# Starting credits on the recycled-buffer semaphores of the expert-scoring and gate stages, with the first trips of two Activation loops peeled

A Trainium2 kernel in raw Bass, reviewed for correctness before it was run.

## The reference

~~~python
import jax, jax.numpy as jnp
from jax import lax
import numpy as np
D_MODEL = 1024
BATCH = 1
SEQ = 512
DEPTH = 1
CONV_GROUPS = 8
ATTN_HEADS = 8
HEAD_DIM = D_MODEL // (CONV_GROUPS + ATTN_HEADS)
CONV_WIDTH = CONV_GROUPS * HEAD_DIM
ATTN_WIDTH = ATTN_HEADS * HEAD_DIM
MIX_WIDTH = CONV_WIDTH + ATTN_WIDTH
IN_WIDTH = 3 * CONV_WIDTH + 3 * ATTN_WIDTH
CONV_K = 3
MOBA_BLOCK = 256
MOBA_TOPK = 3
ATTN_Q_CHUNK = 64
PEER_HEADS = 8
PEER_NKEYS = 128
PEER_N_EXPERTS = PEER_NKEYS * PEER_NKEYS
PEER_DKEY = 256
PEER_TOPK = 16
PEER_TOKEN_CHUNK = 128
NORM_EPS = 1e-6
NEG_INF = -1e30
kernel_name = "hybrid_conv_moba_peer_block"
def rms_norm(x, gain):
    xf = x.astype(jnp.float32)
    y = xf * lax.rsqrt(jnp.mean(xf * xf, axis=-1, keepdims=True) + NORM_EPS)
    return (y * gain.astype(jnp.float32)).astype(x.dtype)
def group_rms_norm(y, gain):
    shp = y.shape
    yg = y.reshape(shp[:-1] + (shp[-1] // HEAD_DIM, HEAD_DIM)).astype(jnp.float32)
    yg = yg * lax.rsqrt(jnp.mean(yg * yg, axis=-1, keepdims=True) + NORM_EPS)
    return (yg.reshape(shp) * gain.astype(jnp.float32)).astype(y.dtype)
def causal_depthwise_conv(u, w):
    C = u.shape[-1]
    rhs = w[:, None, :].astype(u.dtype)
    return lax.conv_general_dilated(u, rhs, window_strides=(1,), padding=[(CONV_K - 1, 0)],
                                    dimension_numbers=("NWC", "WIO", "NWC"),
                                    feature_group_count=C)
def gather_blocks(blocks, idx):
    return jax.vmap(jax.vmap(lambda t, i: t[i]))(blocks, idx)
def moba_attention(q, k, v):
    B, S, H, dh = q.shape
    nb = -(-S // MOBA_BLOCK)
    pad = nb * MOBA_BLOCK - S
    scale = dh ** -0.5
    qh = q.transpose(0, 2, 1, 3)
    kh = jnp.pad(k.transpose(0, 2, 1, 3), ((0, 0), (0, 0), (0, pad), (0, 0)))
    vh = jnp.pad(v.transpose(0, 2, 1, 3), ((0, 0), (0, 0), (0, pad), (0, 0)))
    kb = kh.reshape(B, H, nb, MOBA_BLOCK, dh)
    vb = vh.reshape(B, H, nb, MOBA_BLOCK, dh)
    qblk = jnp.arange(S) // MOBA_BLOCK
    n_sel = min(MOBA_TOPK, nb - 1)
    nc = S // ATTN_Q_CHUNK
    q_c = qh.reshape(B, H, nc, ATTN_Q_CHUNK, dh).transpose(2, 0, 1, 3, 4)
    xs = (jnp.arange(nc), q_c)
    if n_sel > 0:
        kmean = jnp.mean(kb.astype(jnp.float32), axis=3)
        gate = jnp.einsum("bhsd,bhnd->bhsn", qh.astype(jnp.float32), kmean)
        past = jnp.arange(nb)[None, :] < qblk[:, None]
        gate = jnp.where(past, gate, NEG_INF)
        _, sel = lax.top_k(gate, n_sel)
        valid = sel < qblk[:, None]
        sel_c = sel.reshape(B, H, nc, ATTN_Q_CHUNK, n_sel).transpose(2, 0, 1, 3, 4)
        valid_c = valid.reshape(B, H, nc, ATTN_Q_CHUNK, n_sel).transpose(2, 0, 1, 3, 4)
        xs = xs + (sel_c, valid_c)
    def chunk(args):
        ci, qc = args[0], args[1]
        q0 = ci * ATTN_Q_CHUNK
        blk = q0 // MOBA_BLOCK
        k_own = lax.dynamic_index_in_dim(kb, blk, axis=2, keepdims=False)
        v_own = lax.dynamic_index_in_dim(vb, blk, axis=2, keepdims=False)
        qpos = q0 + jnp.arange(ATTN_Q_CHUNK)
        kpos = blk * MOBA_BLOCK + jnp.arange(MOBA_BLOCK)
        own_mask = kpos[None, :] <= qpos[:, None]
        s_own = jnp.einsum("bhqd,bhkd->bhqk", qc, k_own,
                           preferred_element_type=jnp.float32) * scale
        s_own = jnp.where(own_mask, s_own, NEG_INF)
        if n_sel == 0:
            p_own = jax.nn.softmax(s_own, axis=-1).astype(v_own.dtype)
            return jnp.einsum("bhqk,bhkd->bhqd", p_own, v_own)
        selc, validc = args[2], args[3]
        k_sel = gather_blocks(kb, selc)
        v_sel = gather_blocks(vb, selc)
        s_sel = jnp.einsum("bhqd,bhqnkd->bhqnk", qc, k_sel,
                           preferred_element_type=jnp.float32) * scale
        s_sel = jnp.where(validc[..., None], s_sel, NEG_INF)
        n_past = n_sel * MOBA_BLOCK
        s_all = jnp.concatenate([s_sel.reshape(s_sel.shape[:3] + (n_past,)), s_own], axis=-1)
        p = jax.nn.softmax(s_all, axis=-1).astype(v_own.dtype)
        p_sel = p[..., :n_past].reshape(s_sel.shape)
        p_own = p[..., n_past:]
        return (jnp.einsum("bhqnk,bhqnkd->bhqd", p_sel, v_sel)
                + jnp.einsum("bhqk,bhkd->bhqd", p_own, v_own))
    out = lax.map(chunk, xs)
    return out.transpose(1, 0, 3, 2, 4).reshape(B, S, H * dh)
def hybrid_mixer(h, w_in, conv_w, group_gain, w_out):
    B, S, _ = h.shape
    p = h @ w_in
    cuts = [CONV_WIDTH, 2 * CONV_WIDTH, 3 * CONV_WIDTH,
            3 * CONV_WIDTH + ATTN_WIDTH, 3 * CONV_WIDTH + 2 * ATTN_WIDTH]
    gb, gc, hx, q, k, v = jnp.split(p, cuts, axis=-1)
    y_conv = gb * causal_depthwise_conv(gc * hx, conv_w)
    shp = (B, S, ATTN_HEADS, HEAD_DIM)
    y_attn = moba_attention(q.reshape(shp), k.reshape(shp), v.reshape(shp))
    y = group_rms_norm(jnp.concatenate([y_conv, y_attn], axis=-1), group_gain)
    return y @ w_out
def peer_ffn(h, w_pq, sub_keys, u, v):
    B, S, D = h.shape
    T = B * S
    ht = h.reshape(T, D)
    q = (ht @ w_pq).reshape(T, PEER_HEADS, 2, PEER_DKEY // 2)
    s = jnp.einsum("thpd,hpnd->thpn", q, sub_keys,
                   preferred_element_type=jnp.float32)
    s1, i1 = lax.top_k(s[:, :, 0], PEER_TOPK)
    s2, i2 = lax.top_k(s[:, :, 1], PEER_TOPK)
    cand_s = (s1[..., :, None] + s2[..., None, :]).reshape(T, PEER_HEADS, PEER_TOPK * PEER_TOPK)
    cand_i = (i1[..., :, None] * PEER_NKEYS + i2[..., None, :]).reshape(T, PEER_HEADS, PEER_TOPK * PEER_TOPK)
    top_s, pos = lax.top_k(cand_s, PEER_TOPK)
    eidx = jnp.take_along_axis(cand_i, pos, axis=-1)
    g = jax.nn.softmax(top_s, axis=-1)
    nc = T // PEER_TOKEN_CHUNK
    def chunk(args):
        xc, ec, gcw = args
        a = jnp.einsum("td,thkd->thk", xc, u[ec])
        w = (gcw * jax.nn.gelu(a.astype(jnp.float32))).astype(xc.dtype)
        return jnp.einsum("thk,thkd->td", w, v[ec])
    y = lax.map(chunk, (ht.reshape(nc, PEER_TOKEN_CHUNK, D),
                        eidx.reshape(nc, PEER_TOKEN_CHUNK, PEER_HEADS, PEER_TOPK),
                        g.reshape(nc, PEER_TOKEN_CHUNK, PEER_HEADS, PEER_TOPK)))
    return y.reshape(B, S, D)
def setup_inputs(seed: int = 0) -> dict:
    key = jax.random.key(seed)
    ks = jax.random.split(key, 16)
    D = D_MODEL
    def nrm(k, shape, scale):
        return jax.random.normal(k, shape, jnp.float32) * scale
    return {
        "x": nrm(ks[0], (BATCH, SEQ, D), 1.0),
        "c": nrm(ks[1], (BATCH, D), 1.0),
        "ada_w": nrm(ks[2], (DEPTH, D, 6 * D), 0.5 * D ** -0.5),
        "ada_b": nrm(ks[3], (DEPTH, 6 * D), 0.02),
        "mix_pre_gain": 1.0 + nrm(ks[4], (DEPTH, D), 0.02),
        "mix_post_gain": 1.0 + nrm(ks[5], (DEPTH, D), 0.02),
        "w_in": nrm(ks[6], (DEPTH, D, IN_WIDTH), D ** -0.5),
        "conv_w": nrm(ks[7], (DEPTH, CONV_K, CONV_WIDTH), CONV_K ** -0.5),
        "group_gain": 1.0 + nrm(ks[8], (DEPTH, MIX_WIDTH), 0.02),
        "w_out": nrm(ks[9], (DEPTH, MIX_WIDTH, D), MIX_WIDTH ** -0.5),
        "ffn_pre_gain": 1.0 + nrm(ks[10], (DEPTH, D), 0.02),
        "ffn_post_gain": 1.0 + nrm(ks[11], (DEPTH, D), 0.02),
        "peer_wq": nrm(ks[12], (DEPTH, D, PEER_HEADS * PEER_DKEY), D ** -0.5),
        "peer_keys": nrm(ks[13], (DEPTH, PEER_HEADS, 2, PEER_NKEYS, PEER_DKEY // 2), (PEER_DKEY // 2) ** -0.5),
        "peer_u": nrm(ks[14], (DEPTH, PEER_N_EXPERTS, D), D ** -0.5),
        "peer_v": nrm(ks[15], (DEPTH, PEER_N_EXPERTS, D), D ** -0.5),
    }
def reference(x, c, ada_w, ada_b, mix_pre_gain, mix_post_gain, w_in, conv_w, group_gain, w_out,
              ffn_pre_gain, ffn_post_gain, peer_wq, peer_keys, peer_u, peer_v):
    for l in range(DEPTH):
        mod = (jax.nn.silu(c) @ ada_w[l] + ada_b[l])[:, None, :]
        sh1, sc1, g1, sh2, sc2, g2 = jnp.split(mod, 6, axis=-1)
        h = rms_norm(x, mix_pre_gain[l]) * (1.0 + sc1) + sh1
        y = hybrid_mixer(h, w_in[l], conv_w[l], group_gain[l], w_out[l])
        x = x + g1 * rms_norm(y, mix_post_gain[l])
        h = rms_norm(x, ffn_pre_gain[l]) * (1.0 + sc2) + sh2
        y = peer_ffn(h, peer_wq[l], peer_keys[l], peer_u[l], peer_v[l])
        x = x + g2 * rms_norm(y, ffn_post_gain[l])
    return x
_drawn_inputs = setup_inputs
def setup_inputs(seed=0):
    import zlib
    import numpy as np
    out = dict(_drawn_inputs(seed))
    spreads = {}
    factors = {}
    for name, (base, spread) in spreads.items():
        noise = np.random.default_rng([zlib.crc32(name.encode()), seed]).standard_normal(out[name].shape)
        drawn = base * np.exp(spread * noise) if base else spread * noise
        out[name] = __import__('jax').numpy.asarray(drawn.astype(out[name].dtype))
    for name, factor in factors.items():
        out[name] = (out[name] * factor).astype(out[name].dtype)
    return out
~~~

## The kernel before

This version passed the check below.

Parts that the change does not touch are left out, as marked.

~~~python
from contextlib import ExitStack
import numpy as np
import concourse.bass as bass
from concourse import mybir
from concourse.alu_op_type import AluOpType as ALU
ACT = mybir.ActivationFunctionType
F32 = mybir.dt.float32
F16 = mybir.dt.float16
BF16 = mybir.dt.bfloat16
U32 = mybir.dt.uint32
AX = mybir.AxisListType
P = 128
D = 1024
T = 512
KC = D // P
TT = T // P
HD = 64
NCONV = 4
NHEAD = 8
PH = 8
NK = 128
K16 = 16
NE = NK
EPS = 1e-6
NEG = -1e30
W_SCALE = 256.0
G_SCALE = 64.0
UNSCALE = 1.0 / W_SCALE
Y_UNSCALE = 1.0 / (W_SCALE * G_SCALE)
PG1, PG1P, PGG, PG2, PG2P, PC_, PB, PCW = 0, 8, 16, 24, 32, 40, 48, 96
NPAR = 96 + 3 * NCONV
SH1, SC1, GT1, SH2, SC2, GT2 = (8 * j for j in range(6))
WIN_ORDER = list(range(12, 24)) + list(range(4, 12)) + list(range(0, 4))
PAIRS = [("ada", 2 * j) for j in range(8)]
# ... lines 35 to 41 left out
SLOTS = 4
RING = 4
SPLIT0 = {"win": 0, "wout": 24, "wq": 32, "u": 48, "v": 48 + NE}
PAIR_AT = {p: n for n, p in enumerate(PAIRS)}
ADA_SEEN = {}
# ... lines 47 to 51 left out
UNITS = TT * PH
GTOK = 8
GCH = T // GTOK
G0 = UNITS + 8
GBLK = 64
# ... lines 57 to 69 left out
def build(nc, xT, par, ada, win, wout, wq, keys, u, v, out):
    a_dram = nc.dram_tensor("act_spill", (NE, P, T), F32, kind="Internal").ap()
    g_dram = nc.dram_tensor("gate_spill", (T // GBLK, P, NK, GBLK), F32, kind="Internal").ap()
    with ExitStack() as ctx:
        def sb(name, shape, dt=F32):
            return ctx.enter_context(nc.sbuf_tensor(name, shape, dt))
        def sem(name):
            return ctx.enter_context(nc.semaphore(name))
        bank = [ctx.enter_context(nc.psum_tensor(f"bank{b}", [P, 512], F32)) for b in range(8)]
# ... lines 79 to 194 left out
        s_pq = sem("peer_q_ready")
        s_ps = [sem(f"peer_scores_ready{j}") for j in range(2)]
        s_psr = [sem(f"peer_scores_read{j}") for j in range(2)]
        s_rank = sem("rank_ready")
        s_oh = sem("onehot_index_ready")
# ... lines 200 to 207 left out
        s_ohb = sem("oh_b_ready")
        s_oha = [sem(f"oh_a_ready{j}") for j in range(2)]
        s_gb = [sem(f"gate_bank_ready{j}") for j in range(2)]
        s_gev = [sem(f"gates_evacuated{j}") for j in range(2)]
        s_gout = [sem(f"gates_out{j}") for j in range(2)]
        s_gelu = sem("gelu_ready")
        s_aout = [sem(f"act_out{j}") for j in range(4)]
        s_agin = [sem(f"act_gate_in{j}") for j in range(4)]
        s_w32 = sem("weighted_ready")
        s_whi = sem("weighted_hi_ready")
        s_wlo = sem("weighted_lo_ready")
        s_ysum = sem("y_summed")
        s_fin0 = sem("y_first_evacuated")
        s_fin = sem("y_odd_evacuated")
        s_fin2 = sem("out_ready")
        s_out = sem("out_stored")
        s_dve = sem("dve_chain")
        s_act = sem("act_chain")
        s_apart = sem("waits_apart")
        block = ctx.enter_context(nc.Block())
        def apart(eng):
            eng.sem_inc(s_apart, 1)
        def landed(eng, kind, i):
            p = PAIR_AT[(kind, i - i % 2)]
            eng.wait_ge(s_stage[p % SLOTS], 16 * (p // SLOTS + 1))
            return stage[:, p % SLOTS, i % 2, :]
        def landed8(eng, pair0, it, j):
            eng.wait_ge(s_stage[j // 2 % SLOTS], it * 16 + 16 * (pair0 // SLOTS + j // 8 + 1))
            return stage[:, j // 2 % SLOTS, j % 2, :]
        @block.sync
        def _(sp):
            sp.dma_start(par_sb[:, :], par).then_inc(s_par, 16)
            sp.dma_start(x_sb[:, :, :], xT).then_inc(s_x, 16)
            src = {"ada": ada, "win": win, "wout": wout}
            def load_pair(slot, chunks):
                sp.dma_start(stage[:, slot, :, :], chunks.rearrange("n p f -> p n f")).then_inc(s_stage[slot], 16)
            def freed(p):
                kind, i = PAIRS[p]
                if kind == "ada":
                    sp.wait_ge(s_ada, ADA_SEEN[p])
                else:
                    sp.wait_ge(s_lo, SPLIT0[kind] + i + 2)
            for p, (kind, i) in enumerate(PAIRS):
                if p >= SLOTS:
                    freed(p - SLOTS)
                j = WIN_ORDER[i] if kind == "win" else i
                load_pair(p % SLOTS, src[kind][j:j + 2])
                if p == 20:
                    sp.dma_start(keys_sb[:, :, :], keys).then_inc(s_keys, 16)
            for s in range(SLOTS):
                freed(WQ_PAIR0 - SLOTS + s)
                load_pair(s, wq[2 * s:2 * s + 2])
            def load_next(w, row, s0, s):
                sp.wait_ge(s_lo, s0 + 2 * s + 2)
                load_pair(s, w[bass.ds(row + 2 * s, 2)])
            for s in range(SLOTS):
# ... lines 264 to 266 left out
            def spill_a(c, j):
                sp.wait_ge(s_gelu, c + 1)
                sp.dma_start(a_dram[bass.ds(c, 1)].rearrange("n p t -> p (n t)"),
                             a_out[:, j, :]).then_inc(s_aout[j], 16)
            def group(it, after, row):
                for half in range(2):
                    for s in (2 * half, 2 * half + 1):
                        load_next(after, row, it * 8 + SPLIT0["u"], s)
                    for j in range(4):
                        spill_a(it * 8 + 4 * half + j, j)
            def store_gates(blk, b):
                for r in range(2):
                    sp.wait_ge(s_gev[r], blk * 8 + 8)
                sp.dma_start(g_dram[bass.ds(blk, 1)].rearrange("n p i t -> p (n i t)"),
                             gate_buf[:, b, :, :].rearrange("p i t -> p (i t)")).then_inc(s_gout[b], 16)
            with sp.Fori(0, G0 // 8) as it:
                group(it, u, it * 8 + 8)
            with sp.Fori(0, T // GBLK // 2) as it:
                for b in range(2):
                    group(it * 2 + (G0 // 8 + b), u, it * 16 + (G0 + 8 * b + 8))
                    store_gates(it * 2 + b, b)
            with sp.Fori((G0 + GCH) // 8, NE // 8 - 1) as it:
                group(it, u, it * 8 + 8)
            group(NE // 8 - 1, v, 0)
            for j in range(4):
                sp.wait_ge(s_aout[j], 16 * (NE // 4))
            for b in range(2):
                sp.wait_ge(s_gout[b], 16 * (T // GBLK // 2))
            def load_ag(c, j):
                sp.dma_start(a_in[:, j, :], a_dram[bass.ds(c, 1)].rearrange("n p t -> p (n t)")
                             ).then_inc(s_agin[j], 16)
                sp.dma_start(g_in[:, j, :].rearrange("p (b t) -> p b t", b=T // GBLK),
                             g_dram[:, :, bass.ds(c, 1), :].rearrange("b p i t -> p b (i t)")
                             ).then_inc(s_agin[j], 16)
            def v_group(it, last):
                for half in range(2):
                    if not last:
                        for s in (2 * half, 2 * half + 1):
                            load_next(v, it * 8 + 8, it * 8 + SPLIT0["v"], s)
                    if not (last and half):
                        for j in range(4):
                            sp.wait_ge(s_w32, it * 8 + 4 * half + j + 1)
                            load_ag(it * 8 + 4 * half + 4 + j, j)
            for j in range(4):
                load_ag(j, j)
            with sp.Fori(0, NE // 8 - 1) as it:
                v_group(it, False)
            v_group(NE // 8 - 1, True)
            for kc in range(KC):
                sp.wait_ge(s_fin2, kc + 1)
                sp.dma_start(out[:, kc, :], y_f[:, kc, :]).then_inc(s_out, 16)
            sp.wait_ge(s_out, 16 * KC)
        @block.gpsimd
        def _(pool):
# ... lines 321 to 325 left out
            ch.link(pool.memset(group_ones[:, :], 0.0))
            ch.link(pool.memset(eps_sb[:, :], EPS))
            ch.link(pool.memset(group_ones[0:HD, 0:HD], 1.0))
            ch.link(pool.memset(group_ones[HD:P, HD:P], 1.0))
            ch.link(pool.affine_select(out=ident[:, :], in_=ident[:, :], compare_op=ALU.not_equal, fill=1.0,
                                       base=0, pattern=[[-1, P]], channel_multiplier=1))
            ch.link(pool.affine_select(out=mask_bf[:, :], in_=mask_bf[:, :], compare_op=ALU.is_ge, fill=NEG,
                                       base=0, pattern=[[-1, P]], channel_multiplier=1))
            ch.link(pool.tensor_copy(ident_bf[:, :], ident[:, :]))
            ch.link(pool.iota(iota_f[:, :], pattern=[[1, P]], base=0, channel_multiplier=0,
                              allow_small_or_imprecise_dtypes=True))
            ch.link(pool.iota(iota16[:, :], pattern=[[1, K16]], base=0, channel_multiplier=0,
                              allow_small_or_imprecise_dtypes=True))
            pool.memset(conv_in[:, :, 0:2], 0.0).then_inc(s_const, 1)
            for part, tiles in ((0, 0), (1, 24), (2, 32)):
                if tiles:
                    pool.wait_ge(s_tile, tiles)
                for kc in range(KC):
                    m = KC * part + kc
                    pool.wait_ge(s_act32, m + 1)
                    pool.tensor_copy(act_hi[:, kc, :], tmp[:, m % 2, :]).then_inc(s_acthi, 1)
            key_rows = all_i[:, :, :, :].rearrange("p t h k -> p (t h) k")
            with pool.Fori(0, UNITS // 2) as it:
                for r in range(2):
                    pool.wait_ge(s_rank, it * 2 + r + 1)
                    hot = onehot16[:, r, :, :].rearrange("p h (k a) -> p h k a", k=K16)
                    pool.tensor_tensor(
                        out=hot, in0=hot,
                        in1=key_rows[:, bass.ds(it * 4 + 2 * r, 2), :].unsqueeze(2).to_broadcast([P, 2, K16, K16]),
                        op=ALU.mult).then_inc(s_oh, 1)
            pool.wait_ge(s_idx, 1)
            with pool.Fori(0, GCH // 2) as it:
                for r in range(2):
                    pool.wait_ge(s_oha[r], it)
                    pool.wait_ge(s_gb[r], it * 2)
                    pool.tensor_copy(scal[:, r, :, :], idxT[:, :, bass.ds(it * (2 * GTOK) + GTOK * r, GTOK)]
                                     ).then_inc(s_scal, 1)
                    pool.wait_ge(s_scal, it * 2 + r + 1)
                    apart(pool)
                    for t in range(GTOK):
                        ins = pool.tensor_scalar(oh_b[:, r, t, :], iota_f[:, :], scal[:, r, 1, t:t + 1], None,
                                                 ALU.is_equal)
                    ins.then_inc(s_ohb, 1)
        @block.scalar
        def _(act):
# ... lines 371 to 374 left out
            def hi_at(s):
                if s < SPLIT0["wq"]:
                    kind = "win" if s < SPLIT0["wout"] else "wout"
                    piece = landed(act, kind, s - SPLIT0[kind])
                else:
                    piece = landed8(act, WQ_PAIR0, 0, s - SPLIT0["wq"])
                if s >= RING:
# ... lines 382 to 390 left out
                    act.wait_ge(s_rused, r - 1)
                act.activation(rstd[:, r % 2, :], src, ACT.Sqrt, bias=eps_sb[:, :],
                               scale=1.0 / width).then_inc(s_root, 1)
            def scale_shift(which, shift, part):
                for kc in range(KC):
                    act.wait_ge(s_xr, KC * which + kc + 1)
                    act.activation(tmp[:, kc % 2, :], tmp[:, kc % 2, :], ACT.Identity,
                                   bias=mod[:, shift + kc:shift + kc + 1],
                                   scale=amul[:, which, kc:kc + 1]).then_inc(s_act32, 1)
            act.wait_ge(s_par, 16)
            act.activation(silu_c[:, :], par_sb[:, PC_:PC_ + KC], ACT.Silu).then_inc(s_silu, 1)
            act.wait_ge(s_x, 16)
            act.wait_ge(s_const, 1)
            for kc in range(KC):
                square(kc, x_sb[:, kc, :])
            root(0, KC - 1, bank[6][:, :], D)
            act.wait_ge(s_mod, 1)
            scale_shift(0, SH1, 0)
            for s in range(RING):
                hi_at(s)
            for i in range(12):
# ... lines 412 to 415 left out
                elif i < 8:
                    ins = act.activation(kT[:, i - 4, :], src, ACT.Copy, scale=UNSCALE)
                else:
                    if i >= 10:
                        act.wait_ge(s_vtr, i - 9)
# ... lines 421 to 423 left out
            for k in range(36):
                if k < UNITS:
                    n, b = k, k % 2
                    w = P * (n % TT + 1)
# ... lines 428 to 439 left out
                if k % 3 == 2:
# ... lines 441 to 445 left out
                    hi_at(i + RING)
                if k >= 9 and (k - 9) % 8 == 0:
                    pair = (k - 9) // 8
                    act.wait_ge(s_pv, 8 * pair + 8)
# ... lines 450 to 465 left out
            for kc in range(KC):
                act.wait_ge(s_x1, kc + 1)
                square(3 * KC + kc, x_sb[:, kc, :])
            root(10, 4 * KC - 1, bank[6][:, :], D)
            act.wait_ge(s_mod, 2)
            scale_shift(1, SH2, 2)
            with act.Fori(0, 2) as it:
                for j in range(8):
                    act.wait_ge(s_tile, it * 8 + 32 + j + 1)
                    act.wait_ge(s_ps[j % 2], it * 4 + j // 2)
                    act.activation(pq[:, j % 2, :], bank[j % 2][:, :], ACT.Copy, scale=UNSCALE
                                   ).then_inc(s_evac[j % 2], 1)
                    hi(32 + j + RING, landed8(act, WQ_PAIR0, it, j + RING))
            def gelu(c, it, j):
                act.wait_ge(s_tile, c + SPLIT0["u"] + 1)
                act.wait_ge(s_aout[j % 4], it * 32 + 16 * (j // 4))
                act.activation(a_out[:, j % 4, :], bank[j % 2][:, :], ACT.Gelu_apprx_tanh,
                               scale=UNSCALE).then_inc(s_gelu, 1)
                hi(j, landed8(act, U_PAIR0, it, j + RING))
            with act.Fori(0, UNITS // 8) as it:
                for j in range(8):
                    gelu(it * 8 + j, it, j)
            act.wait_ge(s_selv, 1)
            act.activation(sel_v[:, :], sel_v[:, :], ACT.Exp).then_inc(s_selexp, 1)
            for j in range(8):
                gelu(UNITS + j, UNITS // 8, j)
            with act.Fori(0, T // GBLK // 2) as it:
                for b in range(2):
                    act.wait_ge(s_gout[b], it * 16)
                    for j in range(8):
                        gelu(it * 16 + (G0 + 8 * b + j), it * 2 + (G0 // 8 + b), j)
                        for q in range(2):
                            act.wait_ge(s_gb[j % 2], it * 16 + 8 * b + 2 * (j // 2) + q + 1)
                            act.activation(gate_buf[:, b, :, GTOK * j + 4 * q:GTOK * j + 4 * q + 4],
                                           bank[2 + 2 * (j % 2) + q][:, :].rearrange("p (t i) -> p i t", t=4),
                                           ACT.Copy).then_inc(s_gev[j % 2], 1)
            with act.Fori((G0 + GCH) // 8, NE // 8) as it:
                for j in range(8):
                    gelu(it * 8 + j, it, j)
            def w_high(c, j):
                act.wait_ge(s_w32, c + 1)
                act.activation(wgt_hi[:, j % 4, :], wgt[:, j % 2, :], ACT.Copy).then_inc(s_whi, 1)
            def v_group(it, last):
                for j in range(8):
                    if not (last and j >= 6):
                        if j < 2:
                            act.wait_ge(s_tile, it * 8 + SPLIT0["v"] + j - 1)
                        w_high(it * 8 + j + 2, j + 2)
                    if not (last and j >= 4):
                        piece = landed8(act, V_PAIR0, it, j + RING)
                        act.wait_ge(s_tile, it * 8 + SPLIT0["v"] + j + 1)
                        hi(j, piece)
            w_high(0, 0)
            w_high(1, 1)
            with act.Fori(0, NE // 8 - 1) as it:
                v_group(it, False)
            v_group(NE // 8 - 1, True)
            act.wait_ge(s_ysum, 1)
            for kc in range(0, KC, 2):
                ch.link(act.activation(y_f[:, kc, :], bank[kc][:, :], ACT.Copy, scale=Y_UNSCALE))
                if kc == 0:
                    act.sem_inc(s_fin0, 1)
            for kc in range(KC):
                if kc % 2:
# ... lines 530 to 533 left out
        def _(dve):
# ... lines 535 to 540 left out
            def lo_at(s):
                if s < SPLIT0["wq"]:
                    kind = "win" if s < SPLIT0["wout"] else "wout"
                    piece = landed(dve, kind, s - SPLIT0[kind])
                else:
                    piece = landed8(dve, WQ_PAIR0, 0, s - SPLIT0["wq"])
                lo(s, s % RING, piece)
# ... lines 548 to 555 left out
            def norm_rows(which, r, part):
                for kc in range(KC + 1):
                    if kc < KC:
                        if kc >= 2:
                            dve.wait_ge(s_actlo, KC * part + kc - 1)
                        ins = dve.tensor_tensor(tmp[:, kc % 2, :], x_sb[:, kc, :], rstd[:, r % 2, :], ALU.mult)
                        ins.then_inc(s_xr, 1)
                        if kc == KC - 1:
                            dve.wait_ge(s_xr, KC * (which + 1))
                            dve.sem_inc(s_rused, 1)
                    if kc:
                        act_lo_of(KC * part + kc - 1)
            dve.wait_ge(s_par, 16)
            dve.wait_ge(s_ada, 16)
            ch.link(dve.tensor_tensor(mod[:, 0:16], bank[7][:, 0:16], par_sb[:, PB:PB + 16], ALU.add))
            dve.scalar_tensor_tensor(out=amul[:, 0, :], in0=mod[:, SC1:SC1 + 8], scalar=1.0,
                                     in1=par_sb[:, PG1:PG1 + 8], op0=ALU.add, op1=ALU.mult).then_inc(s_mod, 1)
            dve.wait_ge(s_x, 16)
            invert(0)
            norm_rows(0, 0, 0)
            for s in range(RING):
                lo_at(s)
            for i in range(12):
                lo_at(i + RING)
                if i >= 9:
                    v_rows(dve, i - 9) if False else None
                    dve.wait_ge(s_vtr, i - 8)
                    dve.tensor_copy(v_tok[:, :, P * (i - 9):P * (i - 8)],
                                    bank[4 + (i - 9) % 2][:, :].rearrange("p (a b) -> p a b", a=TT)
                                    ).then_inc(s_vtok, 1)
            dve.wait_ge(s_vtr, 4)
            dve.tensor_copy(v_tok[:, :, 3 * P:4 * P], bank[5][:, :].rearrange("p (a b) -> p a b", a=TT)
                            ).then_inc(s_vtok, 1)
            dve.wait_ge(s_const, 1)
            for k in range(36):
                n, b = k, k % 2
                w = P * (n % TT + 1)
                if k < UNITS:
                    dve.wait_ge(s_score, n + 1)
                    if n >= 2:
                        dve.wait_ge(s_exp, n - 1)
                    dve.tensor_reduce(negmax[:, b:b + 1], bank[2 + b][:, 0:w], AX.X, ALU.max,
                                      negate=True).then_inc(s_nmax, 1)
                if k % 3 == 2:
                    i = 12 + k // 3
                    src = bank[i % 2][:, :]
                    j = i % 4
                    if 16 <= i < 20:
# ... lines 604 to 609 left out
                        tap = [par_sb[:, PCW + 3 * j + t:PCW + 3 * j + t + 1] for t in range(3)]
                        ch.link(dve.tensor_scalar(y_sb[:, j, :], conv_in[:, j, 0:T], tap[0], None, ALU.mult))
                        for t in (1, 2):
                            ch.link(dve.scalar_tensor_tensor(out=y_sb[:, j, :], in0=conv_in[:, j, t:T + t],
# ... lines 614 to 658 left out
            dve.wait_ge(s_x1, KC)
            dve.sem_inc(s_rused, 1)
            invert(10)
            norm_rows(1, 10, 2)
# ... lines 663 to 678 left out
                apart(dve)
                for q in range(n):
                    ins = dve.max_index(idx[q][:, 8:16], vals[q][:, 8:16], works[q])
                ch.link(ins)
            steps = 8 * 5
            with dve.Fori(0, 2) as it:
                ch.enter(it, steps)
                for j in range(8):
                    lo(it * 8 + 32 + j + RING, j % RING, landed8(dve, WQ_PAIR0, it, j + RING))
                    dve.wait_ge(s_ps[j % 2], it * 4 + j // 2 + 1)
                    src = bank[2 + j % 2]
                    top16(TT, [top_v[:, q, :] for q in range(TT)], [top_i[:, q, :] for q in range(TT)],
                          [src[:, NK * q:NK * q + NK] for q in range(TT)], [work1[:, q, :] for q in range(TT)])
                    dve.sem_inc(s_psr[j % 2], 1)
                    dve.tensor_copy(all_v[:, :, bass.ds(it * 8 + j, 1), :].rearrange("p t h k -> p t (h k)"),
                                    top_v[:, :, :])
                    ch.link(dve.tensor_copy(
                        all_i[:, :, bass.ds(it * 8 + j, 1), :].rearrange("p t h k -> p t (h k)"), top_i[:, :, :]))
            ch.leave(steps, 2)
            rows = all_v[:, :, :, :].rearrange("p t h k -> p (t h) k")
            def unit(it, j):
# ... lines 700 to 705 left out
                dve.tensor_copy(sel_v[:, bass.ds(it * 128 + K16 * j, K16)], best_v[:, :])
                dve.tensor_scalar(rank[:, r, 0, :], best_p[:, :], 4, None, ALU.logical_shift_right)
                ch.link(dve.tensor_scalar(rank[:, r, 1, :], best_p[:, :], 15, None, ALU.bitwise_and))
                dve.tensor_tensor(onehot16[:, r, :, :].rearrange("p h (k a) -> p (h k) a", a=K16),
                                  rank[:, r, :, :].rearrange("p h k -> p (h k)").unsqueeze(2)
# ... lines 711 to 720 left out
            with dve.Fori(0, UNITS // 8) as it:
# ... lines 722 to 727 left out
                unit_sum(it, 7)
            ch.leave(steps, UNITS // 8)
            sv = sel_v[:, :].rearrange("p (u k) -> p u k", k=K16)
            ch.link(dve.tensor_copy(sel_sum[:, :].unsqueeze(2), sv[:, :, 0:1]))
            dve.tensor_tensor(sv, sv, sel_sum[:, :].unsqueeze(2).to_broadcast([P, UNITS, K16]), ALU.subtract
                              ).then_inc(s_selv, 1)
            g = UNITS // 8
            for j in range(8):
                if j == 1:
# ... lines 737 to 739 left out
                    dve.scalar_tensor_tensor(out=sv, in0=sv, scalar=G_SCALE,
                                             in1=sel_sum[:, :].unsqueeze(2).to_broadcast([P, UNITS, K16]),
                                             op0=ALU.mult, op1=ALU.mult).then_inc(s_gate, 1)
                lo(g * 8 + SPLIT0["u"] + j + RING, j % RING, landed8(dve, U_PAIR0, g, j + RING))
# ... lines 744 to 746 left out
                    dve.tensor_copy(idxT[:, 1, :], bank[3][:, :])
                    ch.link(dve.tensor_copy(gateT[:, :], bank[4][:, :]))
                    ch.link(dve.tensor_copy(gate16[:, :], gateT[:, :]))
                    dve.tensor_copy(idxT[:, 2, :], gate16[:, :])
                    dve.tensor_tensor(idxT[:, 3, :], gateT[:, :], gate16[:, :], ALU.subtract).then_inc(s_idx, 1)
            with dve.Fori(0, GCH // 8) as it:
                for j in range(8):
                    r = j % 2
                    dve.wait_ge(s_scal, it * 8 + j + 1)
                    dve.wait_ge(s_gb[r], it * 8 + 2 * (j // 2))
                    for t in range(GTOK):
                        for q, rows_ in ((2, oh_h), (3, oh_l)):
                            ins = dve.tensor_scalar(rows_[:, r, t, :], iota_f[:, :], scal[:, r, 0, t:t + 1],
                                                    scal[:, r, q, t:t + 1], ALU.is_equal, ALU.mult)
                    ins.then_inc(s_oha[r], 1)
                    lo(it * 8 + SPLIT0["u"] + G0 + j + RING, j % RING,
                       landed8(dve, U_PAIR0 + G0 // 2, it, j + RING))
            with dve.Fori((G0 + GCH) // 8, NE // 8) as it:
                for j in range(8):
                    lo(it * 8 + SPLIT0["u"] + j + RING, j % RING, landed8(dve, U_PAIR0, it, j + RING))
# ... lines 767 to 775 left out
            def v_group(it, last):
                for j in range(8):
                    if not (last and j >= 6):
                        weigh(it * 8 + j + 2, it, j + 2)
                    if not (last and j >= 4):
                        lo(it * 8 + SPLIT0["v"] + j + RING, j % RING, landed8(dve, V_PAIR0, it, j + RING))
            weigh(0, 0, 0)
            weigh(1, 0, 1)
            with dve.Fori(0, NE // 8 - 1) as it:
                v_group(it, False)
            v_group(NE // 8 - 1, True)
            dve.wait_ge(s_ysum, 1)
            for kc in range(1, KC, 2):
                dve.tensor_scalar(y_f[:, kc, :], bank[kc][:, :], Y_UNSCALE, None, ALU.mult).then_inc(s_fin, 1)
            invert(11)
            for kc in range(KC):
# ... lines 792 to 798 left out
        def _(pe):
            def ada_chunk(i):
                w = landed(pe, "ada", i)
                dst, col = (bank[7], i) if i < 40 else (bank[4], i - 40)
                for kc in range(KC):
                    ins = pe.matmul(dst[:, col:col + 1], w[:, P * kc:P * kc + P], silu_c[:, kc:kc + 1],
# ... lines 805 to 810 left out
            def part(s, ring, p, dst):
                if p == 0:
                    pe.wait_ge(s_hi, s + 1)
                if p == 2:
                    pe.wait_ge(s_lo, s + 1)
                w = w_lo if p == 2 else w_hi
                a = act_lo if p == 1 else act_hi
                for kc in range(KC):
                    ins = pe.matmul(dst[:, :], w[:, ring, kc, :], a[:, kc, :], start=(p == 0 and kc == 0),
                                    stop=(p == 2 and kc == KC - 1))
                if p == 2:
                    ins.then_inc(s_tile, 1)
            def tile(s, ring, dst):
                for p in range(3):
                    part(s, ring, p, dst)
            def tile_at(s):
                pe.wait_ge(s_evac[s % 2], s // 2)
                tile(s, s % RING, bank[s % 2])
            pe.wait_ge(s_silu, 1)
            for i in range(8):
                ada_chunk(i)
            pe.wait_ge(s_const, 1)
            for kc in range(KC):
                stat(kc, kc, KC, ones, bank[6])
            for i in range(8, 16):
                ada_chunk(i)
            pe.wait_ge(s_acthi, KC)
            pe.wait_ge(s_actlo, KC)
# ... lines 839 to 853 left out
            def scores(n):
# ... lines 855 to 859 left out
                pe.matmul(dst[:, 0:P * (qt + 1)], qT[r0:r0 + HD, h // 2, P * qt:P * qt + P],
                          kT[r0:r0 + HD, h // 2, 0:P * (qt + 1)], start=True, stop=False)
                pe.matmul(dst[:, P * qt:P * qt + P], ident_bf[:, :], mask_bf[:, :], start=False, stop=True
                          ).then_inc(s_score, 1)
# ... lines 864 to 882 left out
            for k in range(36):
# ... lines 884 to 889 left out
                if k == 1:
                    pe.wait_ge(s_vtok, 4)
                if k < UNITS:
                    scores(k)
                if 1 <= k <= UNITS:
                    transposes(k - 1)
                if 2 <= k <= UNITS + 1:
                    values(k - 2)
                if k % 6 == 5:
# ... lines 899 to 914 left out
            for kc in range(KC):
                stat(3 * KC + kc, kc, KC, ones, bank[6])
            pe.wait_ge(s_acthi, 3 * KC)
            pe.wait_ge(s_actlo, 3 * KC)
            pe.wait_ge(s_keys, 16)
            for b in range(2):
                pe.wait_ge(s_evac[b], 16)
            def peer_scores(it, j):
                pe.wait_ge(s_evac[j % 2], it * 4 + 16 + j // 2 + 1)
                pe.wait_ge(s_psr[j % 2], it * 4 + j // 2)
                for tt in range(TT):
                    ins = pe.matmul(bank[2 + j % 2][:, NK * tt:NK * tt + NK], pq[:, j % 2, P * tt:P * tt + P],
                                    keys_sb[:, bass.ds(it * 8 + j, 1), :].rearrange("p a n -> p (a n)"),
                                    start=True, stop=True)
                ins.then_inc(s_ps[j % 2], 1)
            with pe.Fori(0, 2) as it:
                for j in range(8):
                    pe.wait_ge(s_evac[j % 2], it * 4 + 16 + j // 2)
                    tile(it * 8 + 32 + j, j % RING, bank[j % 2])
# ... lines 934 to 938 left out
            def expert_tile(it, j):
                if j >= 2:
                    pe.wait_ge(s_gelu, it * 8 + j - 1)
                else:
                    pe.wait_ge(s_hi, it * 8 + SPLIT0["u"] + j + 3)
                tile(it * 8 + SPLIT0["u"] + j, j % RING, bank[j % 2])
            with pe.Fori(0, UNITS // 8) as it:
                for j in range(8):
                    expert_tile(it, j)
            for j in range(8):
                expert_tile(UNITS // 8, j)
                if j == 2:
                    pe.wait_ge(s_gate, 1)
                    pe.wait_ge(s_seli, UNITS)
                    for q, src in enumerate((sel_i[:, 0, :], sel_i[:, 1, :], sel_v[:, :])):
                        for tt in range(TT):
                            ins = pe.transpose(bank[2 + q][:, P * tt:P * tt + P], src[:, P * tt:P * tt + P],
                                               ident[:, :])
                    ins.then_inc(s_gtr, 1)
            def spread(it, j):
                r = j % 2
                pe.wait_ge(s_ohb, it * 8 + j + 1)
                pe.wait_ge(s_oha[r], it * 4 + j // 2 + 1)
                pe.wait_ge(s_gev[r], it * 8 + 2 * (j // 2))
                for q in range(2):
                    dst = bank[2 + 2 * r + q]
                    for t in range(4):
                        tok = 4 * q + t
                        pe.matmul(dst[:, P * t:P * t + P], oh_b[:, r, tok, :], oh_h[:, r, tok, :],
                                  start=True, stop=False)
                        ins = pe.matmul(dst[:, P * t:P * t + P], oh_b[:, r, tok, :], oh_l[:, r, tok, :],
                                        start=False, stop=True)
                    ins.then_inc(s_gb[r], 1)
            pe.wait_ge(s_idx, 1)
            with pe.Fori(0, GCH // 8) as it:
                for j in range(8):
                    expert_tile(it + G0 // 8, j)
                    spread(it, j)
            with pe.Fori((G0 + GCH) // 8, NE // 8) as it:
                for j in range(8):
                    expert_tile(it, j)
            pe.wait_ge(s_gelu, NE)
            for r in range(2):
                pe.wait_ge(s_gev[r], GCH)
            for dt in range(KC):
                pe.matmul(bank[dt][:, :], zeros16[:, :], act_hi[:, dt, :], start=True, stop=False)
            def v_tile(it, j, last):
                s = it * 8 + SPLIT0["v"] + j
                c = it * 8 + j
                pe.wait_ge(s_hi, s + 1)
                pe.wait_ge(s_lo, s + 1)
                pe.wait_ge(s_whi, c + 1)
                pe.wait_ge(s_wlo, c + 1)
                for dt in range(KC):
                    for w, a in ((w_hi, wgt_hi), (w_hi, wgt_lo), (w_lo, wgt_hi)):
                        ins = pe.matmul(bank[dt][:, :], w[:, j % RING, dt, :], a[:, j % 4, :], start=False,
                                        stop=(last and j == 7 and w is w_lo))
                ins.then_inc(s_tile, 1)
                return ins
            with pe.Fori(0, NE // 8 - 1) as it:
                for j in range(8):
                    v_tile(it, j, False)
            for j in range(8):
                v_tile(NE // 8 - 1, j, True)
            pe.wait_ge(s_tile, SPLIT0["v"] + NE)
            pe.sem_inc(s_ysum, 1)
            pe.wait_ge(s_fin0, 1)
            for kc in range(KC):
# ... lines 1007 to 1012 left out
def kernel(**inputs):
    import concourse.bacc as bacc
    from concourse.bass_utils import run_bass_kernel_spmd as run
    i = {k: np.asarray(a) for k, a in inputs.items()}
# ... lines 1017 to 1032 left out
    args = [nc.dram_tensor(name, a.shape, mybir.dt.from_np(a.dtype), kind="ExternalInput").ap()
            for name, a in arrays.items()]
    out = nc.dram_tensor("outT", (P, KC, T), F32, kind="ExternalOutput").ap()
# ... lines 1036 to 1040 left out
~~~

## The change

Several loops hand buffers and PSUM banks back and forth with waits that asked for a count of zero on the first trip. The change gives the ten semaphores `s_gev`, `s_psr`, `s_oha`, `s_ps` and `s_gb` (two each) one starting credit, `PRIMED`, from the engine that produces them, and raises every wait on them by the same amount. Where the producer is a DMA (`s_aout`, `s_gout`), the first trip of the Activation loop is peeled and the empty wait is left out. A dead `v_rows` line is removed as well.

~~~diff
--- before.py
+++ after.py
@@ -223,8 +223,9 @@
         s_out = sem("out_stored")
         s_dve = sem("dve_chain")
         s_act = sem("act_chain")
         s_apart = sem("waits_apart")
+        PRIMED = 1
         block = ctx.enter_context(nc.Block())
         def apart(eng):
             eng.sem_inc(s_apart, 1)
         def landed(eng, kind, i):
@@ -275,9 +276,9 @@
                     for j in range(4):
                         spill_a(it * 8 + 4 * half + j, j)
             def store_gates(blk, b):
                 for r in range(2):
-                    sp.wait_ge(s_gev[r], blk * 8 + 8)
+                    sp.wait_ge(s_gev[r], blk * 8 + 8 + PRIMED)
                 sp.dma_start(g_dram[bass.ds(blk, 1)].rearrange("n p i t -> p (n i t)"),
                              gate_buf[:, b, :, :].rearrange("p i t -> p (i t)")).then_inc(s_gout[b], 16)
             with sp.Fori(0, G0 // 8) as it:
                 group(it, u, it * 8 + 8)
@@ -355,10 +356,10 @@
                         op=ALU.mult).then_inc(s_oh, 1)
             pool.wait_ge(s_idx, 1)
             with pool.Fori(0, GCH // 2) as it:
                 for r in range(2):
-                    pool.wait_ge(s_oha[r], it)
-                    pool.wait_ge(s_gb[r], it * 2)
+                    pool.wait_ge(s_oha[r], it + PRIMED)
+                    pool.wait_ge(s_gb[r], it * 2 + PRIMED)
                     pool.tensor_copy(scal[:, r, :, :], idxT[:, :, bass.ds(it * (2 * GTOK) + GTOK * r, GTOK)]
                                      ).then_inc(s_scal, 1)
                     pool.wait_ge(s_scal, it * 2 + r + 1)
                     apart(pool)
@@ -396,8 +397,10 @@
                     act.wait_ge(s_xr, KC * which + kc + 1)
                     act.activation(tmp[:, kc % 2, :], tmp[:, kc % 2, :], ACT.Identity,
                                    bias=mod[:, shift + kc:shift + kc + 1],
                                    scale=amul[:, which, kc:kc + 1]).then_inc(s_act32, 1)
+            for r in range(2):
+                act.sem_inc(s_gev[r], PRIMED)
             act.wait_ge(s_par, 16)
             act.activation(silu_c[:, :], par_sb[:, PC_:PC_ + KC], ACT.Silu).then_inc(s_silu, 1)
             act.wait_ge(s_x, 16)
             act.wait_ge(s_const, 1)
@@ -471,35 +474,42 @@
             scale_shift(1, SH2, 2)
             with act.Fori(0, 2) as it:
                 for j in range(8):
                     act.wait_ge(s_tile, it * 8 + 32 + j + 1)
-                    act.wait_ge(s_ps[j % 2], it * 4 + j // 2)
+                    act.wait_ge(s_ps[j % 2], it * 4 + j // 2 + PRIMED)
                     act.activation(pq[:, j % 2, :], bank[j % 2][:, :], ACT.Copy, scale=UNSCALE
                                    ).then_inc(s_evac[j % 2], 1)
                     hi(32 + j + RING, landed8(act, WQ_PAIR0, it, j + RING))
-            def gelu(c, it, j):
+            def gelu(c, it, j, first=False):
                 act.wait_ge(s_tile, c + SPLIT0["u"] + 1)
-                act.wait_ge(s_aout[j % 4], it * 32 + 16 * (j // 4))
+                if not (first and j < 4):
+                    act.wait_ge(s_aout[j % 4], it * 32 + 16 * (j // 4))
                 act.activation(a_out[:, j % 4, :], bank[j % 2][:, :], ACT.Gelu_apprx_tanh,
                                scale=UNSCALE).then_inc(s_gelu, 1)
                 hi(j, landed8(act, U_PAIR0, it, j + RING))
-            with act.Fori(0, UNITS // 8) as it:
+            for j in range(8):
+                gelu(j, 0, j, first=True)
+            with act.Fori(1, UNITS // 8) as it:
                 for j in range(8):
                     gelu(it * 8 + j, it, j)
             act.wait_ge(s_selv, 1)
             act.activation(sel_v[:, :], sel_v[:, :], ACT.Exp).then_inc(s_selexp, 1)
             for j in range(8):
                 gelu(UNITS + j, UNITS // 8, j)
-            with act.Fori(0, T // GBLK // 2) as it:
+            def gate_buffers(it, first):
                 for b in range(2):
-                    act.wait_ge(s_gout[b], it * 16)
+                    if not first:
+                        act.wait_ge(s_gout[b], it * 16)
                     for j in range(8):
                         gelu(it * 16 + (G0 + 8 * b + j), it * 2 + (G0 // 8 + b), j)
                         for q in range(2):
-                            act.wait_ge(s_gb[j % 2], it * 16 + 8 * b + 2 * (j // 2) + q + 1)
+                            act.wait_ge(s_gb[j % 2], it * 16 + 8 * b + 2 * (j // 2) + q + 1 + PRIMED)
                             act.activation(gate_buf[:, b, :, GTOK * j + 4 * q:GTOK * j + 4 * q + 4],
                                            bank[2 + 2 * (j % 2) + q][:, :].rearrange("p (t i) -> p i t", t=4),
                                            ACT.Copy).then_inc(s_gev[j % 2], 1)
+            gate_buffers(0, True)
+            with act.Fori(1, T // GBLK // 2) as it:
+                gate_buffers(it, False)
             with act.Fori((G0 + GCH) // 8, NE // 8) as it:
                 for j in range(8):
                     gelu(it * 8 + j, it, j)
             def w_high(c, j):
@@ -564,8 +574,11 @@
                             dve.wait_ge(s_xr, KC * (which + 1))
                             dve.sem_inc(s_rused, 1)
                     if kc:
                         act_lo_of(KC * part + kc - 1)
+            for r in range(2):
+                dve.sem_inc(s_psr[r], PRIMED)
+                dve.sem_inc(s_oha[r], PRIMED)
             dve.wait_ge(s_par, 16)
             dve.wait_ge(s_ada, 16)
             ch.link(dve.tensor_tensor(mod[:, 0:16], bank[7][:, 0:16], par_sb[:, PB:PB + 16], ALU.add))
             dve.scalar_tensor_tensor(out=amul[:, 0, :], in0=mod[:, SC1:SC1 + 8], scalar=1.0,
@@ -577,9 +590,8 @@
                 lo_at(s)
             for i in range(12):
                 lo_at(i + RING)
                 if i >= 9:
-                    v_rows(dve, i - 9) if False else None
                     dve.wait_ge(s_vtr, i - 8)
                     dve.tensor_copy(v_tok[:, :, P * (i - 9):P * (i - 8)],
                                     bank[4 + (i - 9) % 2][:, :].rearrange("p (a b) -> p a b", a=TT)
                                     ).then_inc(s_vtok, 1)
@@ -684,9 +696,9 @@
             with dve.Fori(0, 2) as it:
                 ch.enter(it, steps)
                 for j in range(8):
                     lo(it * 8 + 32 + j + RING, j % RING, landed8(dve, WQ_PAIR0, it, j + RING))
-                    dve.wait_ge(s_ps[j % 2], it * 4 + j // 2 + 1)
+                    dve.wait_ge(s_ps[j % 2], it * 4 + j // 2 + 1 + PRIMED)
                     src = bank[2 + j % 2]
                     top16(TT, [top_v[:, q, :] for q in range(TT)], [top_i[:, q, :] for q in range(TT)],
                           [src[:, NK * q:NK * q + NK] for q in range(TT)], [work1[:, q, :] for q in range(TT)])
                     dve.sem_inc(s_psr[j % 2], 1)
@@ -752,9 +764,9 @@
             with dve.Fori(0, GCH // 8) as it:
                 for j in range(8):
                     r = j % 2
                     dve.wait_ge(s_scal, it * 8 + j + 1)
-                    dve.wait_ge(s_gb[r], it * 8 + 2 * (j // 2))
+                    dve.wait_ge(s_gb[r], it * 8 + 2 * (j // 2) + PRIMED)
                     for t in range(GTOK):
                         for q, rows_ in ((2, oh_h), (3, oh_l)):
                             ins = dve.tensor_scalar(rows_[:, r, t, :], iota_f[:, :], scal[:, r, 0, t:t + 1],
                                                     scal[:, r, q, t:t + 1], ALU.is_equal, ALU.mult)
@@ -825,8 +837,11 @@
                     part(s, ring, p, dst)
             def tile_at(s):
                 pe.wait_ge(s_evac[s % 2], s // 2)
                 tile(s, s % RING, bank[s % 2])
+            for r in range(2):
+                pe.sem_inc(s_ps[r], PRIMED)
+                pe.sem_inc(s_gb[r], PRIMED)
             pe.wait_ge(s_silu, 1)
             for i in range(8):
                 ada_chunk(i)
             pe.wait_ge(s_const, 1)
@@ -920,9 +935,9 @@
             for b in range(2):
                 pe.wait_ge(s_evac[b], 16)
             def peer_scores(it, j):
                 pe.wait_ge(s_evac[j % 2], it * 4 + 16 + j // 2 + 1)
-                pe.wait_ge(s_psr[j % 2], it * 4 + j // 2)
+                pe.wait_ge(s_psr[j % 2], it * 4 + j // 2 + PRIMED)
                 for tt in range(TT):
                     ins = pe.matmul(bank[2 + j % 2][:, NK * tt:NK * tt + NK], pq[:, j % 2, P * tt:P * tt + P],
                                     keys_sb[:, bass.ds(it * 8 + j, 1), :].rearrange("p a n -> p (a n)"),
                                     start=True, stop=True)
@@ -957,10 +972,10 @@
                     ins.then_inc(s_gtr, 1)
             def spread(it, j):
                 r = j % 2
                 pe.wait_ge(s_ohb, it * 8 + j + 1)
-                pe.wait_ge(s_oha[r], it * 4 + j // 2 + 1)
-                pe.wait_ge(s_gev[r], it * 8 + 2 * (j // 2))
+                pe.wait_ge(s_oha[r], it * 4 + j // 2 + 1 + PRIMED)
+                pe.wait_ge(s_gev[r], it * 8 + 2 * (j // 2) + PRIMED)
                 for q in range(2):
                     dst = bank[2 + 2 * r + q]
                     for t in range(4):
                         tok = 4 * q + t
@@ -978,9 +993,9 @@
                 for j in range(8):
                     expert_tile(it, j)
             pe.wait_ge(s_gelu, NE)
             for r in range(2):
-                pe.wait_ge(s_gev[r], GCH)
+                pe.wait_ge(s_gev[r], GCH + PRIMED)
             for dt in range(KC):
                 pe.matmul(bank[dt][:, :], zeros16[:, :], act_hi[:, dt, :], start=True, stop=False)
             def v_tile(it, j, last):
                 s = it * 8 + SPLIT0["v"] + j
~~~

## The check

The check is the build for the chip, then a run in the instruction-level simulator with its race detector on. The run must end, and the outputs must be finite and agree with the reference within bounds. The ways it can end:

A. it passes
B. a data race: two accesses to the same memory (SBUF, PSUM or DRAM) that nothing orders, a PSUM bank conflict among them
C. a semaphore race: a wait that different increments can meet, or an increment or clear that is not ordered with a wait and can change what the wait sees
D. deadlock or hang: instructions wait on each other for ever, whether the build finds the cycle, the simulator stops, or the run times out
E. NaN or inf turns up in an output or on the way
F. wrong values: finite, but they differ from the reference by more than the check allows
G. a read of memory that was never written or still holds another tile's data, or an access out of bounds
H. the build refuses the kernel: no space, an operand or instruction that the hardware rules do not allow, or a check of the builder such as low-precision accumulation
I. the chip stops the program with an error

## The review, before the run

The main risk is a primed semaphore with a wait that was not raised. That wait would then pass one increment early.

**Scores, `s_ps` and `s_psr`.** `peer_scores(it, j)` is, within its parity, number `it*4 + j//2`.
- After it, `s_ps` stands at `it*4 + j//2 + 2`, which is the DVE's `+ 1 + PRIMED`.
- Activation overwrites `pq[:, j % 2]` at `it*4 + j//2 + PRIMED`, when the previous use of that slot is done. At the first trip this is 1, met by the credit alone.
- PE reuses `bank[2 + j % 2]` on `s_psr >= it*4 + j//2 + PRIMED`. DVE adds one per unit, so this also matches.

**Gate one-hots, `s_oha`.** There are 64 chunks, 32 per parity.
- Pool overwrites `scal[:, r]` on `it + PRIMED`. That is exactly `it` earlier chunks finished on DVE, plus the credit.
- PE's `spread` waits for `it*4 + j//2 + 1 + PRIMED`, which is its own chunk.

**Gate banks, `s_gb`.** PE adds two per chunk.
- Pool's `it*2 + PRIMED` and DVE's `it*8 + 2*(j//2) + PRIMED` both mean that all earlier chunks of that parity are multiplied.
- Activation's `it*16 + 8*b + 2*(j//2) + q + 1 + PRIMED` names the exact half. For it=0, b=0, j=0, q=0 it is 2, so the credit cannot release an unwritten bank.

**Evacuation, `s_gev`.** Activation adds two per chunk, which is 8 per parity per block and 64 over 8 blocks.
- `store_gates` waits `blk*8 + 8 + PRIMED`.
- `spread` waits `it*8 + 2*(j//2) + PRIMED`.
- The guard before the V tiles take all eight banks is `GCH + PRIMED` = 65, the final value.

**Semaphore ordering.** Each credit comes from the engine that makes all later increments of that semaphore: Activation for `s_gev`, DVE for `s_psr` and `s_oha`, PE for `s_ps` and `s_gb`. The `sem_inc` stands before that engine's first wait in the main sequence. The first count is therefore always the credit, and no second engine can supply it. A sequencer increment may overtake earlier engine work, but nothing earlier feeds these semaphores. Later `then_inc` updates fire on completion of instructions issued afterwards.

**Deadlock.** No credit depends on data. All are issued before the long waits, and no wait exceeds its final count.

**Peeled `gelu`.** UNITS is 32, so trip 0 is static and `Fori(1, UNITS // 8)` gives 1 to 3.
- Every tile from 0 to 31 occurs once, in the same order.
- For j < 4 the omitted wait was for 0. For j >= 4 the wait of 16 on `s_aout[j % 4]` remains, so `a_out` is not overwritten before its first spill lands.
- `landed8` receives `it` = 0 and yields the old first-trip counts.
- `s_tile` still orders the PSUM read and the reuse of the weight ring.

**Peeled `gate_buffers`.** T // GBLK // 2 is 4: one static trip, then 1 to 3.
- Both `gate_buf` halves are fresh in trip 0, so no `s_gout` wait is needed.
- From trip 1 the wait `it * 16` protects each half, and it also keeps one store in flight per semaphore.
- `gelu` is called with c = G0 + 8b + j and group G0//8 + b, as before.

**Other points.** PE, DVE and SP keep their trip counts. The loops are per engine and already differed in length, so peeling on Activation alone is allowed. Register expressions gain only a constant. `sem_inc` was already used on all three engines. Arithmetic, shapes, dtypes and PSUM start flags are untouched. The removed `v_rows` call sat behind `if False`.

**Least trust.** This goes to the omitted lines, above all the five after `tile(...)` in PE's peer loop, where a primed semaphore might be waited on with its old count. The listed producer and consumer pairs are complete without such a wait. Banks 2 and 3 are next written only after `s_gate` and `s_seli >= UNITS`, so a stale `s_psr` wait there would probably do no harm.

Chances: A 0.91, B 0.02, C 0.03, D 0.02, E 0.003, F 0.005, G 0.004, H 0.006, I 0.002.

Forecast: A

## The result

The version passed the check.

## Which parts matter

Each of these was run through the same check:

- the change without its part at lines 688 to 829 (from `dve.wait_ge(s_ps[j % 2], it * 4 + j // 2 + 1)`) of the kernel before: deadlocked ("DeadlockException: Deadlock detected! / simulate(): machine quiescent with 7 timeline(s) still parked — deadlock: /   core 0 I-144: parked on SemWait { wait: SyncWait { sync_type: semaphore, id: 109, ant_name: Some("lo_ready"), wait_mode: sem_ge_imm, wait_value: Some(38), wait_reg: None }, receive_overhead_ns: 0 }")
- the change without its part at lines 924 to 982 (from `pe.wait_ge(s_psr[j % 2], it * 4 + j // 2)`) of the kernel before: failed with a data race ("PsumBankConflict: PSUM bank conflict (core 0): PE WRITE(bank2) and the earlier DVE READ(bank2) both use PSUM bank 2, partitions 0-31, and nothing orders them: the earlier instruction is DVE instruction #251 and engine PE is only synchronized with DVE instructions through #238. Two engines may not access one 2048-byte PSUM bank within the same 32-partition quadrant at the same time, reads included and whether or not their bytes overlap (here partitions 0-127 on DVE and 0-127 on PE): the bank is one single-ported RAM per partition and the hardware does not")

## Why

The change holds because each primed semaphore has its credit, and every visible wait on it is raised by the same one. The two runs with parts left out show what each half does.

**The credit on `s_ps`.**
- In its weight-query loop, after its wait on `s_tile`, Activation waits `s_ps[j % 2]` for `it * 4 + j // 2 + PRIMED`. It then copies into `pq` and increments `s_evac`.
- In `peer_scores`, PE first waits `s_evac[j % 2]` for `it * 4 + 16 + j // 2 + 1`. It then multiplies and increments `s_ps`.
- At it=0, j=0 Activation needs 1 and PE needs 17. PE has already waited for 16 before the loop, so the seventeenth must come from that copy.
- With `pe.sem_inc(s_ps[r], PRIMED)` in place, Activation's first wait passes.

The run without lines 688 to 829 loses PE's credits for `s_ps` and `s_gb`, and DVE's raised waits on both. It deadlocked with seven timelines parked. By the order above, Activation's wait stands before its copy, so Activation waits for PE. PE's wait stands before its `s_ps` increment, so PE waits for Activation.

The only wait printed is `lo_ready` at 38. That fits SP behind the ring, since `load_next` with s0=32 and s=2 asks for 38. The message does not name the engine, so this is inferred.

**The raised wait on `s_psr`.** PE writes `bank[2 + j % 2]` after `pe.wait_ge(s_psr[j % 2], it * 4 + j // 2 + PRIMED)`. Bank 2 is written at j=0 and again at j=2, where the wait is now 2: the credit plus DVE's increment after reading j=0. Without `PRIMED` the wait is 1, which the credit alone meets.

The run without lines 924 to 982 kept the credits but lost the raised waits in `peer_scores`, in `spread` and before the V tiles. It failed with PE writing bank 2 against an unordered DVE read of bank 2. That points to `s_psr`, because what `spread` writes is read by Activation, and DVE's reads of the transposed banks come before `s_idx`, which PE waits for ahead of `spread`. The run does not test the `s_oha` and `s_gev` waits separately.

**The gate stage.** The counts close at both ends.
- `s_gb` ends at 1 + 2·32 = 65 per parity, and Activation's last wait is 48 + 8 + 6 + 1 + 1 + 1 = 65. Its first is 2, so the credit alone does not release an unwritten bank.
- `s_oha` ends at 33, and the last `spread` waits 28 + 3 + 1 + 1 = 33.
- `s_gev` ends at 65, the value of `GCH + PRIMED` before the V tiles take all eight banks.

Each of these credits comes from the engine that makes all the visible later increments.

**The peeled trips.** `gelu(j, 0, j, first=True)` drops only waits that asked for 0. For j ≥ 4 the wait for 16 on `s_aout[j % 4]` stays. `gate_buffers(0, True)` meets two fresh halves of `gate_buf`, and later trips wait `it * 16`. Starting either loop again at 0 after the peel would repeat its trip and upset `s_gelu` (not run).

**Not settled.** Both runs drop groups of lines, so neither shows which single line is enough to fail. No run tests the peeled trips or the credits on `s_gev`, `s_psr` and `s_oha` alone. The version before also passed, so nothing shows a fault in the old waits for zero.

## On a chip

The pass orders accesses as the simulator models them. `dve.sem_inc(s_psr[j % 2], 1)` is a separate increment after `top16`, and the Trainium skill's page "PSUM — Partial Sum Buffer" says an increment on a sequencer instruction is no sign that earlier engine work has completed. Whether it comes after the bank reads on a chip rests on `ch.link`, whose body is left out above, as is part of `top16`.

## The review in hindsight

The forecast of a pass was right. The deciding step was pairing each primed semaphore with every wait on it and working out the values, as in "At the first trip this is 1, met by the credit alone." The deadlock run bears that line out. The opening risk, a wait left unraised that "would then pass one increment early", is what the bank-conflict run points to on `s_psr`.

One clause is too weak on its own. Under deadlock the review wrote "no wait exceeds its final count". That does not exclude a ring: without the credit Activation's first wait is for 1 while eight later increments per parity exist in the code, and it still never passes, because the first of them needs the copy behind the wait. The clause beside it, "All are issued before the long waits", and the line in the scores section supply the check it lacks: whether the first wait is met before anything in the ring has to move.

## What to carry to other kernels

When a semaphore gets a starting credit, list every wait on it on every engine and check that all rise by the same amount: with the credits kept and PE's raised waits dropped, nothing ordered a PE write of a PSUM bank after DVE's read of it. Then check the reverse on the first trip: a raised wait without its credit closed a ring between two engines. For deadlock, ask whether the first wait can be met before the ring moves, and then each later one in turn; a sufficient final count does not by itself exclude a ring.
